# A change to a kernel

A Trainium2 kernel in raw Bass. Each change is traced through the code before it is run; then its result is given, and at the end why.

## The inputs

From the reference program:

~~~python
D_MODEL = 1024
BATCH = 1
SEQ = 512
DEPTH = 2
BLOCK_Q = 128
EPS = 1e-6
NEG_INF = -1e30
ROPE_THETA = 10000.0
MLA_HEADS = 8
MLA_Q_RANK = 256
MLA_KV_RANK = 128
MLA_NOPE = 64
MLA_ROPE = 32
MLA_QK = MLA_NOPE + MLA_ROPE
MLA_V = 64
SB_HEADS = 8
SB_DIM = 64
SB_WIDTH = SB_HEADS * SB_DIM
FOX_HEADS = 16
FOX_DIM = 64
FOX_WIDTH = FOX_HEADS * FOX_DIM
D_FF = ((8 * D_MODEL // 3 + 255) // 256) * 256
EVEN_IN = MLA_Q_RANK + MLA_KV_RANK + MLA_ROPE + 3 * SB_WIDTH
EVEN_OUT = MLA_HEADS * MLA_V + SB_WIDTH
ODD_IN = 3 * FOX_WIDTH + FOX_HEADS
ODD_OUT = FOX_WIDTH
DEPTH_2 = 1
N_MEM = 256
MLSTM_HEADS = 4
MLSTM_HEAD_DIM = D_MODEL // MLSTM_HEADS
MLSTM_DIM = MLSTM_HEADS * MLSTM_HEAD_DIM
MLSTM_CHUNK = 128
CONV_WIDTH = 4
SGU_GROUPS = 8
SGU_GROUP_DIM = D_MODEL // SGU_GROUPS
SGU_DIM = SGU_GROUPS * SGU_GROUP_DIM
SGU_CHUNK = 128
N_BRANCH = 2
IN_WIDTHS = (2 * MLSTM_DIM, MLSTM_DIM, MLSTM_DIM, MLSTM_HEADS, MLSTM_HEADS, SGU_DIM, SGU_DIM, N_BRANCH * D_MODEL)
def setup_inputs(seed=0):
    out = dict(first_inputs(seed))
    for name, value in second_inputs(seed + 1).items():
        if name != "x":
            out[name + "_2"] = value
    return out
def setup_inputs(seed=0):
    import zlib
    import numpy as np
    out = dict(_drawn_inputs(seed))
    spreads = {}
    factors = {'l0_mla_q_a_norm': 3.482,
     'l0_mla_q_norm': 2.677,
     'l0_mla_k_norm': 2.927,
     'norm_mix_g_2': 4.083,
     'b_gate_2': 8.0,
     'conv_b_2': 35.214,
     'mh_norm_g_2': 8.0,
     'sgu_norm_g_2': 5.923,
     'b_s_2': 5.2,
     'norm_x_g_2': 8.0,
     'norm_mem_g_2': 8.0,
     'norm_moe_g_2': 3.078,
     'b_rg_2': 29.988,
     'b_re_2': 19.912,
     'norm_f_g_2': 7.947}
    for name, (base, spread) in spreads.items():
        noise = np.random.default_rng([zlib.crc32(name.encode()), seed]).standard_normal(out[name].shape)
        drawn = base * np.exp(spread * noise) if base else spread * noise
        out[name] = __import__('jax').numpy.asarray(drawn.astype(out[name].dtype))
    for name, factor in factors.items():
        out[name] = (out[name] * factor).astype(out[name].dtype)
    return out
~~~

## The kernel

This version passes the check below. Parts that the changes do not touch are left out, as marked.

~~~python
from contextlib import ExitStack
import numpy as np
import concourse.bass as bass
from concourse import mybir
F32 = mybir.dt.float32
I32 = mybir.dt.int32
F32R = mybir.dt.float32r
U32 = mybir.dt.uint32
ALU = mybir.AluOpType
ACT = mybir.ActivationFunctionType
AX = mybir.AxisListType.X
P = 128
S = 512
NT = S // P
D = 1024
KD = D // P
# ... lines 17 to 20 left out
SLOT = 4096
NS = 3
PIECE = 2048
# ... lines 24 to 28 left out
QK = NOPE + RO
MH = 8
# ... lines 31 to 41 left out
G8 = 8
NE = 32
# ... lines 44 to 50 stand in the diff
        self.h, self.l, self.high_f = high, low, high.bitcast(F32)
    def __getitem__(self, at):
        return Pair(self.h[at], self.l[at])
class Chain:
    def __init__(self, eng, sem):
        self.eng, self.sem, self.n = eng, sem, 0
    def mark(self, ins):
        self.n += 1
        ins.then_inc(self.sem, 1)
# ... lines 60 to 68 left out
def kernel_body(nc, I, out):
# ... lines 70 to 72 left out
    def sb(name, shape, dt=F32):
        return ctx.enter_context(nc.sbuf_tensor(name, shape, dt))
    def sem(name):
        return ctx.enter_context(nc.semaphore(name))
    with ctx:
        def sb_twice(name, shape):
            plain = sb(name, shape)
            at = nc.sbuf_base - 4 * int(np.prod(shape[1:]))
            return plain, nc.alloc_sbuf_tensor_at(name + "_parts", shape, F32R, offset=at)
        ident = sb("ident", [P, P])
# ... lines 83 to 85 left out
        rank1 = sb("rank1", [P, P])
# ... lines 87 to 90 left out
        eidx = sb("eidx", [P, NE])
# ... lines 92 to 114 left out
        actT, actR = sb_twice("actT", [P, KD, S])
# ... lines 116 to 120 left out
        def area(base, off, *shape, dt=F32):
            n = int(np.prod(shape))
            assert base + off + n <= free, (off, n, free - base)
            at = (base + off, n, dt == F32R)
            if at not in placed:
                placed[at] = nc.alloc_sbuf_tensor_at(f"area{len(placed)}", [P, n], dt, offset=arena + 4 * (base + off))
            v = placed[at][:, :]
            if len(shape) == 2:
                v = v.rearrange("p (a b) -> p a b", b=shape[1])
            if len(shape) == 3:
                v = v.rearrange("p (a b c) -> p a b c", b=shape[1], c=shape[2])
            return v
# ... lines 133 to 139 left out
        def moe(off, *shape):
            return area(NS * SLOT + NMB * 2 * MP, off, *shape)
        ps = ctx.enter_context(nc.psum_tensor("ps", [P, NBANK, BANK], F32))
# ... lines 143 to 169 left out
        s_pt, s_pe = sem("s_pt"), sem("s_pe")
# ... lines 171 to 179 stand in the diff
        q_ms, q_mr, q_dg, q_mt, q_mh = (sem(n) for n in ("q_ms", "q_mr", "q_dg", "q_mt", "q_mh"))
        l_ws, l_me = sem("l_ws"), sem("l_me")
        b_sc, b_t1, b_sp, b_m1, b_w, b_m2 = (sem(n) for n in ("b_sc", "b_t1", "b_sp", "b_m1", "b_w", "b_m2"))
# ... lines 183 to 196 stand in the diff
            counts[s.name] = b + n
# ... lines 198 to 206 left out
        class Weights:
            def __init__(self, loads, kt, n, runs, last=True):
# ... lines 209 to 217 left out
                for i, (k0, k1) in enumerate(self.cuts):
                    b = len(pieces) % 2
                    used = (mm, self.m0 + runs) if last and i == len(self.cuts) - 1 else (pu, use(pu, 1) + 1)
# ... lines 221 to 223 left out
            def product(self, pe, operands, dst, free, need=None, mid=None):
                for i, (k0, k1) in enumerate(self.cuts):
                    pe.wait_ge(w_lo, self.at + i + 1)
# ... lines 227 to 244 left out
        def high(eng, p):
# ... lines 246 to 251 left out
            else:
                eng.activation(w.h, raw, ACT.Copy).then_inc(w_hi, 1)
        def low(dve, p):
            raw, _, w, _ = pieces[p]
            dve.wait_ge(w_hi, p + 1)
            dve.tensor_tensor(w.l, raw, w.high_f, ALU.subtract).then_inc(w_lo, 1)
# ... lines 258 to 288 left out
        class Groups:
# ... lines 290 to 302 left out
            def wait_free(self, eng, g):
                if self.held[g]:
                    other, at = self.held[g]
                    if other.freed[at][0]:
                        eng.wait_ge(*other.freed[at])
# ... lines 308 to 313 left out
        class Norm:
# ... lines 315 to 322 left out
            def chunk_act(self, act, k):
# ... lines 324 to 327 left out
                act.activation(low_x.h[:, k, :], xT[:, k, :], ACT.Copy, scale=self.g(k)).then_inc(n_hi, 1)
# ... lines 329 to 368 left out
        def norm_stage(src, dst, gain, tiles, buf, early=None):
# ... lines 370 to 474 left out
        def take_act(act, src, dst, scale=1.0):
# ... lines 476 to 478 left out
        def plain_stage(jobs, gr, norm, norm_job, norm_g, split, meet=True):
            order = [job for job, _, _, _ in jobs]
# ... lines 481 to 518 left out
        def out_stage(src, wts, gain, row=True, before=None, ready=None):
# ... lines 520 to 526 left out
            first = jobs[0].w.at
# ... lines 528 to 578 left out
        def product_stage(oT, need, first, wts, gain, row=True):
# ... lines 580 to 608 left out
        def ffn(norm, before, wg, wu, wd, gain, row=True):
# ... lines 610 to 618 left out
            for c0, c1 in runs:
# ... lines 620 to 628 left out
                for h in range(2):
                    for a, b in ((k0, mid), (mid, k1)):
                        jobs.append((Cols(gr, g, gu[:, a - k0:, :], S,
                                          [(kpc(wd[a * P:b * P, h * 512:h * 512 + 512]), 0)], kt=b - a,
                                          more=b < k1, past=a > k0), "down" if b == k1 else "more", (h, a)))
# ... lines 634 to 720 left out
        class Attention:
# ... lines 722 to 833 left out
            def dve(self, dve, ch, v):
                units, mlstm, length = self.units, self.mlstm, self.length
                last = 4 <= v < units + 4 and len(self.vb) > 1
# ... lines 837 to 1059 left out
        def angles_dve(dve, ch):
# ... lines 1061 to 1065 left out
            magic = 1.5 * 2.0 ** 23
# ... lines 1067 to 1106 left out
        if on(1):
# ... lines 1108 to 1182 left out
            def l0_act(act, ch):
# ... lines 1184 to 1225 left out
                for n in range(2 * NT):
# ... lines 1227 to 1230 left out
                    dst = head_sq[:, n % 2, 0:MH * QK] if n < NT else (
# ... lines 1232 to 1383 left out
            Pb2, PT2, T1 = work(3072, 4, 512), work(5120, 2, 512), work(6144, 4, 512)
# ... lines 1385 to 1420 left out
            def sb_copy(act, u):
                if 0 <= u < U0:
# ... lines 1423 to 1426 left out
                    act.activation(PT2[:, u % 2, 0:L], ps[:, 5, 0:L], ACT.Copy).then_inc(b_pe, 1)
# ... lines 1428 to 1435 left out
            def sb_less(dve, ch, u, scanned):
                if 0 <= u < U0:
                    p = Pb2[:, u % 4, 0:causal(u)]
                    ch.wait(scanned)
                    dve.tensor_tensor(p, sb_bank(u), p, ALU.subtract).then_inc(b_w, 1)
# ... lines 1441 to 1512 left out
        nothing = maskz[:, 0:256].rearrange("p (o c) -> p o c", o=1).to_broadcast([P, 4, 256])
# ... lines 1514 to 1520 stand in the diff
            FW = 65
            PAIR = 4 * NT * FW
            fox_qk = work(A0, KD * PAIR).rearrange("p (a w b t c) -> p a w b t c", a=KD, w=2, b=2, t=NT)
# ... lines 1524 to 1560 left out
            def fp_act(act, ch):
                n = 0
                fsp.start(act)
                for job, R, j in qk_jobs:
# ... lines 1565 to 1567 left out
                    for t in range(NT):
# ... lines 1569 to 1572 left out
                        act.activation(head_rows(R, t, j), job.src(t).rearrange("p (a b c) -> p a b c", b=2, c=64),
                                       ACT.Copy, scale=rx[:, t:t + 1]).then_inc(ea, 1)
# ... lines 1575 to 1636 left out
            def fp_po(po, ch):
# ... lines 1638 to 1640 left out
                for which, R in enumerate((FQr, FKr)):
# ... lines 1642 to 1644 left out
                    po.tensor_tensor(s_, s_, nhalf[:, :].to_broadcast([P, nn]), ALU.pow).then_inc(rsd, 1)
# ... lines 1646 to 1658 left out
            first, to = [], 2 * PIECE * (1 - len(pieces) % 2)
# ... lines 1660 to 1667 left out
        if on(5):
# ... lines 1669 to 1938 left out
            def mg_dve(dve, ch):
# ... lines 1940 to 1944 left out
                def finish(n, j, t):
                    kind, half, bcol = spec[j][1:]
# ... lines 1947 to 2009 left out
            def mg_po(po, ch):
                po.wait_ge(q_rd, 1)
                ch(po.tensor_scalar(st[:, 0:16], st[:, 0:16], 1.0 / DH, EPS, ALU.mult, ALU.add))
                po.tensor_tensor(st[:, 0:16], st[:, 0:16], nhalf[:, :].to_broadcast([P, 16]), ALU.pow).then_inc(q_rt, 1)
# ... lines 2014 to 2017 left out
                po.tensor_tensor(ss[:, 0:4], ss[:, 0:4], nhalf[:, :].to_broadcast([P, 4]), ALU.pow).then_inc(q_vr, 1)
# ... lines 2019 to 2023 left out
                po.tensor_tensor(ss[:, 4:6], ss[:, 4:6], nhalf[:, :].to_broadcast([P, 2]), ALU.pow).then_inc(q_mr, 1)
# ... lines 2025 to 2028 left out
        if on(6):
# ... lines 2030 to 2058 left out
            first, to = [], 2 * PIECE * (1 - len(pieces) % 2)
# ... lines 2060 to 2066 left out
        if on(7):
            NR, NPB = 5, 4
            PB = NR * SLOT
# ... lines 2070 to 2092 stand in the diff
            ROW = early_work(1808, NT, NE)
            T32 = early_work(1936, 2 * NT, NE)
            LT = early_work(2192, S)
# ... lines 2096 to 2098 left out
            extra = early_work(2752, NE)
            before_e = early_work(2784, NE)
            shift = early_work(2816, NE)
            row0 = early_work(2848, NE)
# ... lines 2103 to 2110 stand in the diff
            gt = Groups(8, "X")
            for g in range(8):
                gt.freed[g] = norm.freed if g == 1 else (None, 0)
            m_lt, m_lg, m_as, m_rk, m_e1, m_e2 = (sem(n) for n in ("m_lt", "m_lg", "m_as", "m_rk", "m_e1", "m_e2"))
            m_xt, m_id, m_is, m_fin, m_sel = (sem(n) for n in ("m_xt", "m_id", "m_is", "m_fin", "m_sel"))
# ... lines 2116 to 2121 stand in the diff
            def first_of(dve, ch, oh, vals, m, n, tmpv):
                ch(dve.tensor_reduce(m, vals, AX, ALU.max))
                ch(dve.tensor_tensor(oh, vals, b3(m, n), ALU.is_equal))
                ch(dve.tensor_tensor(oh, oh, desc[:, NE - n:NE].rearrange("p (o c) -> p o c", o=1
                                                                          ).to_broadcast([P, NT, n]), ALU.mult))
                ch(dve.tensor_reduce(tmpv, oh, AX, ALU.max))
# ... lines 2128 to 2152 stand in the diff
                        to = ps[:, 2 + 2 * (t % 3) + c, j * P:j * P + P]
                        pe.matmul(to, low_x.h[:, 4 * c + j, t * P:t * P + P], identR[:, :], start=True, stop=False)
                        m = pe.matmul(to, low_x.l[:, 4 * c + j, t * P:t * P + P], identR[:, :], start=False, stop=True)
                m.then_inc(m_xt, 1)
            def router_pe(pe):
# ... lines 2158 to 2179 left out
                wide = P + NE
                pe.matmul(ps[:, 0, 0:wide], tri[:, :], flat, start=True, stop=False)
                for d in range(1, NT + 1):
                    m = pe.matmul(ps[:, 0, NE * d:wide], ones[:, :], flat[:, 0:wide - NE * d], start=False, stop=(d == NT))
# ... lines 2184 to 2190 stand in the diff
                                      start=(t == 0), stop=(t == NT - 1))
                    m.then_inc(m_fr, 1)
                turn_rows(pe, 0)
            def first_rows_act(act):
                for c in range(2):
                    act.wait_ge(m_fr, c + 1)
                    act.activation(XR[0][:, c * 512:c * 512 + 512], ps[:, 2 + c, :], ACT.Copy).then_inc(m_fe, 1)
            def router_act(act, ch):
                act.activation(identR[:, :], ident[:, :], ACT.Copy).then_inc(m_id, 1)
# ... lines 2200 to 2212 left out
                act.activation(s1[:, 5, :], s1[:, 5, :], ACT.Exp).then_inc(m_e2, 1)
            def router_dve(dve, ch):
                norm.sums_dve(dve, gt, 1)
# ... lines 2216 to 2222 stand in the diff
                    ch.mark(dve.scalar_tensor_tensor(out=LG[:, t, :],
# ... lines 2224 to 2229 left out
                T1 = T32[:, 0:NT, :]
# ... lines 2231 to 2241 left out
                first_of(dve, ch, A2[:, NT:2 * NT, :], T1, m2, NE, w_)
                dve.tensor_tensor(As[:, 0:NT, :], A2[:, 0:NT, :], A2[:, NT:2 * NT, :], ALU.add).then_inc(m_as, 1)
                dve.tensor_tensor(s1[:, 5, :], m2, m1, ALU.subtract).then_inc(m_e1, 1)
# ... lines 2245 to 2265 stand in the diff
                for k in range(2):
# ... lines 2267 to 2274 left out
                ch(dve.tensor_scalar(s1[:, 7, :], s1[:, 5, :], 1.0, None, ALU.add))
                ch(dve.tensor_tensor(s1[:, 6, :], s1[:, 6, :], s1[:, 7, :], ALU.mult))
                ch(dve.reciprocal(gate[:, 0, :], s1[:, 6, :]))
# ... lines 2278 to 2284 stand in the diff
                                     ALU.is_lt))
                ch(dve.tensor_reduce(val[0:1, 1:1 + NOVER], h1, AX, ALU.add))
                ch(dve.tensor_scalar(val[0:1, 1:1 + NOVER], val[0:1, 1:1 + NOVER], NE - 1.0, None, ALU.min))
                dve.tensor_copy(ft[0:1, :], val[0:1, :]).then_inc(m_done, 1)
            def ex_po(po, ch):
# ... lines 2290 to 2293 left out
                po.wait_ge(zeroed, 16 * len(blocks_to_zero))
                for k in range(2):
                    for t in range(NT):
                        po.indirect_dma_start(
                            out=xs, out_offset=bass.IndirectOffsetOnAxis(ap=rowu[:, k * NT + t:k * NT + t + 1], axis=0),
                            in_=xn[:, t, :], in_offset=None).then_inc(m_sc, 16)
# ... lines 2300 to 2306 stand in the diff
                    act.wait_ge(x_use, p - NPB + 1)
                act.activation(w.h, raw, ACT.Copy).then_inc(x_hi, 1)
            def split_low(dve, p):
# ... lines 2310 to 2408 stand in the diff
                    for q in range(NOVER):
                        nest.enter_context(eng.If(n_over > q))
# ... lines 2411 to 2534 stand in the diff
            fsq = area(0, 8 * D, D)
            y = area(0, 9 * D, NT, D)
# ... lines 2537 to 2556 left out
            def fin_dve(dve, ch):
# ... lines 2558 to 2561 left out
                for t in range(NT):
                    for k in range(2):
# ... lines 2564 to 2566 left out
                        if k == 0:
                            dve.wait_ge(tr, trf + t + 1)
                            rows = ps[:, 2 * t:2 * t + 2, :]
                        else:
                            rows = y[:, t, :].rearrange("p (b c) -> p b c", b=2)
# ... lines 2572 to 2598 left out
        def run(eng, which, chain):
            ch = Chain(eng, chain)
            met = 0
            for n, st_ in enumerate(stages):
                if which == 3:
                    for at, dst, src, s in late:
                        if at == n:
                            eng.dma_start(dst, src).then_inc(s, 16)
# ... lines 2607 to 2625 left out
        def _(sp):
            def small_rows():
                for dst, src in crows[NROW:]:
                    sp.dma_start(dst, src).then_inc(c_row, 16)
# ... lines 2630 to 2632 left out
            for c, (loads, kt, n, _) in enumerate(chunks):
                if c >= NS:
                    sp.wait_ge(w_lo, chunks[c - NS][3])
                v = ring[c % NS][:, :kt * n].rearrange("p (k c) -> p k c", c=n)
                for src, c0 in loads:
                    with nc.allow_non_contiguous_dma(reason="narrow weights: gates and router"):
                        sp.dma_start(v[:, :, c0:c0 + src.shape[2]], src).then_inc(w_full[c % NS], 16)
# ... lines 2640 to 2645 left out
                if FIRST_ZERO <= c < FIRST_ZERO + len(blocks_to_zero):
                    if c == FIRST_ZERO:
                        sp.wait_ge(c_id, 1)
# ... lines 2649 to 2651 left out
            assert len(chunks) >= FIRST_ZERO + len(blocks_to_zero)
            if on(7):
                def load(i, e):
# ... lines 2655 to 2666 stand in the diff
                sp.wait_ge(m_done, 1)
                sp.wait_ge(m_gt, 2)
# ... lines 2669 to 2687 stand in the diff
                for t in range(NT):
                    sp.wait_ge(xsd, last_x[1] + t + 1)
                    sp.dma_start(out[0, t * P:(t + 1) * P, :], y[:, t, :]).then_inc(out_s, 16)
            sp.wait_ge(out_s, 16 * NT)
# ... lines 2692 to 2715 left out
~~~

## The check

Each version is built for the chip and then run in the instruction-level simulator with its race detector on. The run must end, and the outputs must be finite and agree with the reference within bounds. A version can fail by a data race, a semaphore race, a deadlock, NaN or inf, wrong values, a read of memory that it has not written, or a refusal by the build. The simulator fills memory that was never written with NaN and refuses most reads of bytes that still belong to an earlier tile. The race detector takes semaphore waits and drains, with what follows from them, as order. Queue order serves between TensorE's matmuls and transposes, except in the row-tile case below; on another engine it does not order a compute instruction's write after an earlier compute instruction's read, whatever the distance. It also counts as data races, when nothing orders them, two engines on one PSUM bank and 32-partition quadrant, reads included; two matmuls from different row tiles of one tiling mode into one bank and quadrant; and two Pool instructions in which different Q7 cores both read or both write the same 16 partitions, the cores being counted from each operand's start partition. A wait on an engine's compute instruction covers its earlier compute instructions. Most reads of SBUF or PSUM bytes last written under another tensor's name are refused, padding included.

## Change 1, to the kernel above

~~~diff
--- before.py
+++ after.py
@@ -44,7 +44,9 @@
 NGR = 4
 EPG = NE // NGR
 EF = 512
-NOVER = 7
+BL = 64
+NOVER = 15
+NROWS = 3072
 START, END = 1, 7
 class Pair:
     def __init__(self, high, low):
@@ -171,9 +173,9 @@
         s_o, s_on = sem("s_o"), sem("s_on")
         s_nm, s_oh, s_ol = sem("s_nm"), sem("s_oh"), sem("s_ol")
         s_pr, s_pre = sem("s_pr"), sem("s_pre")
-        s_t1, s_sp, s_m1, s_w, s_m2 = sem("s_t1"), sem("s_sp"), sem("s_m1"), sem("s_w"), sem("s_m2")
+        s_t1 = sem("s_t1")
         out_s = sem("out_s")
-        f_ab, f_ln, f_sum, f_cum, f_ct = (sem(n) for n in ("f_ab", "f_ln", "f_sum", "f_cum", "f_ct"))
+        f_ab, f_ln, f_sum, f_cum = (sem(n) for n in ("f_ab", "f_ln", "f_sum", "f_cum"))
         i_in, i_ct = sem("i_in"), sem("i_ct")
         q_hs, q_rd, q_rt, q_hn = (sem(n) for n in ("q_hs", "q_rd", "q_rt", "q_hn"))
         q_vs, q_vr, q_vn, q_wt, q_wm, q_mix = (sem(n) for n in ("q_vs", "q_vr", "q_vn", "q_wt", "q_wm", "q_mix"))
@@ -183,14 +185,14 @@
         b_ex, b_pt, b_pe, b_o, b_on = (sem(n) for n in ("b_ex", "b_pt", "b_pe", "b_o", "b_on"))
         h_hi, h_rk, h_sq, h_rd, h_sum, h_inv = (sem(n) for n in ("h_hi", "h_rk", "h_sq", "h_rd", "h_sum", "h_inv"))
         m_gxh, m_gxl, m_gt = sem("m_gxh"), sem("m_gxl"), sem("m_gt")
-        m_si, m_hb, m_tr, m_hh, m_hl = sem("m_si"), sem("m_hb"), sem("m_tr"), sem("m_hh"), sem("m_hl")
+        m_si, m_hb, m_tr, m_hh = sem("m_si"), sem("m_hb"), sem("m_tr"), sem("m_hh")
         m_o, m_st = sem("m_o"), sem("m_st")
         x_hi, x_lo, x_use = sem("x_hi"), sem("x_lo"), sem("x_use")
         g_in = [sem(f"g_in{j}") for j in range(8)]
         g_use = sem("g_use")
         if on(7):
-            obuf = nc.dram_tensor("expert_rows", [(NE + NOVER) * P, D], F32, kind="Internal").ap()
-            xs = nc.dram_tensor("expert_inputs", [(NE + NOVER) * P, D], F32, kind="Internal").ap()
+            obuf = nc.dram_tensor("expert_rows", [NROWS, D], F32, kind="Internal").ap()
+            xs = nc.dram_tensor("expert_inputs", [NROWS, D], F32, kind="Internal").ap()
         counts = {}
         def use(s, n):
             b = counts.get(s.name, 0)
@@ -1514,7 +1516,7 @@
         FIRST_ZERO = 10
         blocks_to_zero = []
         if on(7):
-            blocks_to_zero = [(xs, n) for n in range(NE + NOVER)] + [(obuf, n) for n in range(NE, NE + NOVER)]
+            blocks_to_zero = [(xs, n) for n in range(NROWS // P)] + [(obuf, n) for n in range(NE * BL // P, NROWS // P)]
         if on(2):
             norm, split = ffn(norm, split, I["l0_w_gate"], I["l0_w_up"], I["l0_w_down"], G_A1, False)
         if on(3):
@@ -2070,23 +2072,23 @@
             EX = PB + NPB * 2 * PIECE
             def moe(off, *shape):
                 return area(EX, off, *shape)
-            def moe_parts(high, low, *shape):
-                return Pair(*(area(EX, off, *shape, dt=F32R) for off in (high, low)))
             def early_work(off, *shape):
                 return area(3 * SLOT, off, *shape)
             raws = ring + [area(0, i * SLOT, SLOT) for i in range(NS, NR)]
             XR = [moe(0, D), moe(D, D)]
             HS = moe(2048, 512)
             HB = moe(2560, 512)
-            HT = moe_parts(3072, 3584, 4, P)
+            HT = moe(3072, 4, P)
+            US = moe(3584, 512)
             OB = moe(4096, D)
-            s1 = early_work(3712, 16, NT)
+            s1 = early_work(3920, 16, NT)
             gate = rinv[:, :].rearrange("p (k t) -> p k t", k=2)
             identR = area(PB + 2 * 2 * PIECE, 0, P, dt=F32R)
             gfin = moe(0, D)
-            x_halves = actR[:, :, :].rearrange("p (b a) s -> p b (a s)", b=4)
-            XT = [Pair(*(x_halves[:, 2 * b + i, :].rearrange("p (k s) -> p k s", s=P) for i in range(2)))
-                  for b in range(2)]
+            def pair_of_blocks(v, i):
+                return v[:, 4 * i:4 * i + 4, :].rearrange("p a s -> p (a s)").rearrange(
+                    "p (b k c) -> p b k c", b=2, k=KD)
+            XT = [pair_of_blocks(actR, i) for i in range(2)]
             LG = early_work(1024, NT, NGR + NE)
             A2 = early_work(1168, 2 * NT, NE)
             As = early_work(1424, NT + 1, NE)
@@ -2103,8 +2105,9 @@
             val = early_work(2880, 16)
             hits = early_work(2912, NOVER, NE)
             xn = area(4 * SLOT, 0, NT, D)
-            chosen = early_work(3136, NT, P)
-            first_rank = early_work(3648, NT)
+            chosen = early_work(3392, NT, P)
+            chosen_by_block = early_work(3392, 2 * NT, BL)
+            first_rank = early_work(3904, NT, 2)
             rowu = sb("rowu", [P, 2 * NT], U32)
             rw = Weights([(kpc(I["w_rg_2"][0]), 0), (kpc(I["w_re_2"][0]), NGR)], KD, P, 1)
             split.w.append(rw)
@@ -2116,6 +2119,7 @@
             m_fr, m_fe = sem("m_fr"), sem("m_fe")
             m_xn, m_row, m_done, m_sc = sem("m_xn"), sem("m_row"), sem("m_done"), sem("m_sc")
             m_xr = [sem("m_xr0"), sem("m_xr1")]
+            m_gl, m_gs, m_ul, m_us, m_dn, m_hz = (sem(n) for n in ("m_gl", "m_gs", "m_ul", "m_us", "m_dn", "m_hz"))
             w_raw = w_moe + [sem(f"w_raw{i}") for i in range(NS, NR)]
             def b3(v, n):
                 return v.rearrange("p (a o) -> p a o", o=1).to_broadcast([P, v.shape[1], n])
@@ -2128,25 +2132,23 @@
                 ch(dve.tensor_tensor(oh, oh, b3(tmpv, n), ALU.is_equal))
             order = [(0, 0), (0, 1)]
             for n in range(NE):
-                order += ([(0, 2), (1, 0), (1, 1)] if n == 0 else
-                          [(n + 1, 0), (n, 2), (n + 1, 1)] if n + 1 < NE else [(n, 2)])
+                order += [(n + 1, 0), (n + 1, 1), (n, 2)] if n + 1 < NE else [(n, 2)]
             for n in range(NE, NE + NOVER):
                 order += [(n, j) for j in range(3)]
             place_of = {m: i for i, m in enumerate(order)}
-            def pieces_of(n, j):
-                i = place_of[n, j]
-                return 2 * i, 2 * i + 1
-            def used(n, j):
-                return pieces_of(n, j)[1] + 1
+            def piece(n, j, half):
+                return 4 * n + 2 * j + half
+            def rows_of(n):
+                return n // 2 if n < NE else NE // 2 + n - NE
+            def side_of(n):
+                return n % 2 if n < NE else 0
             def raw_matrix(i):
                 return raws[i % NR].rearrange("p (k c) -> p k c", c=(EF, EF, D)[order[i][1]])
             def split_of(p):
-                w = raw_matrix(p // 2)
-                kt = w.shape[1] // 2
+                w = raw_matrix(place_of[p // 4, p % 4 // 2])
                 at = 2 * PIECE * (p % NPB)
                 h = p % 2
-                return w[:, kt * h:kt * h + kt, :], Pair(*(area(PB, at + o, kt, w.shape[2], dt=F32R)
-                                                           for o in (0, PIECE)))
+                return w[:, 4 * h:4 * h + 4, :], Pair(*(area(PB, at + o, 4, EF, dt=F32R) for o in (0, PIECE)))
             def rows_pe(pe, t):
                 for c in range(2):
                     for j in range(4):
@@ -2184,7 +2186,7 @@
                 m.then_inc(m_rk, 1)
             def first_rows_pe(pe):
                 pe.wait_ge(m_xn, NT)
-                pe.wait_ge(m_sel, NT)
+                pe.wait_ge(m_sel, 1)
                 for c in range(2):
                     for t in range(NT):
                         m = pe.matmul(ps[:, 2 + c, :], chosen[:, t, :], xn[:, t, c * 512:c * 512 + 512],
@@ -2216,7 +2218,7 @@
                 dve.wait_ge(mm, rw.m0 + 1)
                 dve.tensor_copy(LT[0:NGR + NE, :], ps[0:NGR + NE, 0, :]).then_inc(m_lt, 1)
                 ch.mark(dve.memset(As[:, NT, :], 0.0))
-                ch.mark(dve.tensor_scalar(row0, eidx[:, :], float(P), -1.0, ALU.mult, ALU.add))
+                ch.mark(dve.tensor_scalar(row0, eidx[:, :], float(BL), -1.0, ALU.mult, ALU.add))
                 dve.wait_ge(m_lg, 1)
                 norm.wait_col(dve)
                 for t in range(NT):
@@ -2245,21 +2247,25 @@
                 split_low(dve, 0)
                 dve.wait_ge(m_rk, 1)
                 RK = ps[:, 0, 0:P].rearrange("p (t e) -> p t e", t=NT)
-                ch(dve.tensor_tensor(first_rank, RK[:, :, 0], As[:, 0:NT, 0], ALU.mult))
-                for t in range(NT):
-                    dve.tensor_scalar(chosen[:, t, :], rank1[:, :], first_rank[:, t:t + 1], None,
-                                      ALU.is_equal).then_inc(m_sel, 1)
+                ch(dve.tensor_tensor(first_rank, RK[:, :, 0:2], As[:, 0:NT, 0:2], ALU.mult))
+                wide = [P, 2 * NT, BL]
+                dve.tensor_tensor(chosen_by_block,
+                                  rank1[:, 0:BL].rearrange("p (o s) -> p o s", o=1).to_broadcast(wide),
+                                  first_rank.rearrange("p t b -> p (t b)").rearrange("p (a o) -> p a o", o=1
+                                                                                    ).to_broadcast(wide),
+                                  ALU.is_equal).then_inc(m_sel, 1)
                 cnt = ps[:, 0, P:P + NE]
-                ch(dve.tensor_scalar(extra, cnt, P + 0.5, None, ALU.is_gt))
-                ch(dve.scalar_tensor_tensor(out=extra, in0=cnt, scalar=2 * P + 0.5, in1=extra, op0=ALU.is_gt, op1=ALU.add))
-                ch(dve.scalar_tensor_tensor(out=extra, in0=cnt, scalar=3 * P + 0.5, in1=extra, op0=ALU.is_gt, op1=ALU.add))
+                magic = 1.5 * 2.0 ** 23
+                ch(dve.tensor_scalar(extra, cnt, 1.0 / BL, -1.0 / BL - 0.5 + 0.5 / BL, ALU.mult, ALU.add))
+                ch(dve.tensor_scalar(extra, extra, magic, magic, ALU.add, ALU.max))
+                ch(dve.tensor_scalar(extra, extra, magic, None, ALU.subtract))
                 ch(dve.tensor_tensor_scan(before_e, ones[:, 0:NE], extra, 0.0, ALU.mult, ALU.add))
                 ch.mark(dve.tensor_tensor(ROW, RK, row0.rearrange("p (o e) -> p o e", o=1).to_broadcast([P, NT, NE]),
                                           ALU.add))
                 ch(dve.tensor_tensor(shift, before_e, extra, ALU.subtract))
                 ch(dve.tensor_tensor(shift, shift, eidx[:, :], ALU.subtract))
-                ch(dve.tensor_scalar(shift, shift, float(P), float((NE - 1) * P), ALU.mult, ALU.add))
-                ch(dve.scalar_tensor_tensor(out=T1, in0=RK, scalar=P + 0.5,
+                ch(dve.tensor_scalar(shift, shift, float(BL), float((NE - 1) * BL), ALU.mult, ALU.add))
+                ch(dve.scalar_tensor_tensor(out=T1, in0=RK, scalar=BL + 0.5,
                                             in1=shift.rearrange("p (o e) -> p o e", o=1).to_broadcast([P, NT, NE]),
                                             op0=ALU.is_gt, op1=ALU.mult))
                 ch(dve.tensor_tensor(ROW, ROW, T1, ALU.add))
@@ -2278,7 +2284,6 @@
                 ch.mark(dve.tensor_tensor(gate[:, 1, :], gate[:, 0, :], s1[:, 5, :], ALU.mult))
                 h1 = hits[0:1, :, :]
                 wide = [1, NOVER, NE]
-                ch.mark(dve.memset(val[:, 8:16], 0.0))
                 ch.mark(dve.tensor_copy(val[:, 0:1], before_e[:, NE - 1:NE]))
                 ch(dve.tensor_tensor(h1, before_e[0:1, :].rearrange("p (o c) -> p o c", o=1).to_broadcast(wide),
                                      rank1[0:1, 0:NOVER].rearrange("p (q o) -> p q o", o=1).to_broadcast(wide),
@@ -2300,7 +2305,7 @@
                     po.memset(em[:, k:k + 1], 0.0).then_inc(m_is, 1)
             def split_high(act, p):
                 raw, w = split_of(p)
-                i = p // 2
+                i = place_of[p // 4, p % 4 // 2]
                 if p % 2 == 0:
                     act.wait_ge(w_raw[i % NR], 16 * (i // NR + 1))
                 if p >= NPB:
@@ -2310,99 +2315,104 @@
                 raw, w = split_of(p)
                 dve.wait_ge(x_hi, p + 1)
                 dve.tensor_tensor(w.l, raw, w.high_f, ALU.subtract).then_inc(x_lo, 1)
-            def turn_rows(pe, n):
-                if n:
-                    pe.wait_ge(m_xr[n % 2], 16 * (n // 2 + n % 2))
+            def turn_rows(pe, m):
+                if m:
+                    pe.wait_ge(m_xr[m % 2], 16 * (m // 2 + m % 2))
                 else:
                     pe.wait_ge(m_fe, 2)
                 for half in range(2):
-                    if n:
-                        pe.wait_ge(m_gxl, 2 * (n - 1) + half + 1)
+                    if m:
+                        pe.wait_ge(m_gxl, 2 * (m - 1) + half + 1)
                     for j in range(4):
-                        m = pe.transpose(ps[:, 2 + half, j * P:j * P + P],
-                                         XR[n % 2].rearrange("p (s k) -> p k s", k=KD)[:, 4 * half + j, :], ident[:, :])
-                    m.then_inc(m_gt, 1)
-            def cols_high(act, n):
+                        t = pe.transpose(ps[:, 2 + half, j * P:j * P + P],
+                                         XR[m % 2].rearrange("p (s k) -> p k s", k=KD)[:, 4 * half + j, :], ident[:, :])
+                    t.then_inc(m_gt, 1)
+            def turned_rows(half, sides):
+                return ps[:, 2 + half, :].rearrange("p (k b s) -> p b k s", k=4, b=2)[:, 0:sides]
+            def cols_high(act, m, sides=2):
                 for half in range(2):
-                    act.wait_ge(m_gt, 2 * n + half + 1)
-                    act.activation(XT[n % 2].h[:, 4 * half:4 * half + 4, :],
-                                   ps[:, 2 + half, :].rearrange("p (k s) -> p k s", k=4), ACT.Copy).then_inc(m_gxh, 1)
-            def cols_low(dve, n):
+                    act.wait_ge(m_gt, 2 * m + half + 1)
+                    act.activation(XT[m % 2][:, 0:sides, 4 * half:4 * half + 4, 0:BL], turned_rows(half, sides),
+                                   ACT.Copy).then_inc(m_gxh, 1)
+            def cols_low(dve, m, sides=2):
                 for half in range(2):
-                    dve.wait_ge(m_gxh, 2 * n + half + 1)
-                    d = XT[n % 2][:, 4 * half:4 * half + 4, :]
-                    dve.tensor_tensor(d.l, ps[:, 2 + half, :].rearrange("p (k s) -> p k s", k=4), d.high_f,
-                                      ALU.subtract).then_inc(m_gxl, 1)
-            def three(pe, dst, a, b, first, last):
-                pe.matmul(dst, a.h, b.h, start=first, stop=False)
-                pe.matmul(dst, a.l, b.h, start=False, stop=False)
-                return pe.matmul(dst, a.h, b.l, start=False, stop=last)
+                    dve.wait_ge(m_gxh, 2 * m + half + 1)
+                    k = slice(4 * half, 4 * half + 4)
+                    dve.tensor_tensor(XT[m % 2][:, 0:sides, k, BL:P], turned_rows(half, sides),
+                                      XT[m % 2][:, 0:sides, k, 0:BL].bitcast(F32), ALU.subtract).then_inc(m_gxl, 1)
             def up(pe, n, j, half):
-                p = pieces_of(n, j)[half]
-                if half == 0:
-                    if j == 0:
-                        pe.wait_ge(m_gxl, 2 * n + (2 if n else 1))
-                        if n:
-                            pe.wait_ge(m_si, n)
-                    elif n:
-                        pe.wait_ge(m_hb, n)
-                if n == 0 and j == 0 and half:
-                    pe.wait_ge(m_gxl, 2)
+                if half == 0 and n:
+                    pe.wait_ge(*((m_gs, n) if j == 0 else (m_us, n)))
+                if j == 0:
+                    pe.wait_ge(m_gxl, 2 * rows_of(n) + half + 1)
+                p = piece(n, j, half)
                 pe.wait_ge(x_lo, p + 1)
-                w = split_of(p)[1]
+                x, w = XT[rows_of(n) % 2], split_of(p)[1]
                 for k in range(4):
-                    m = three(pe, ps[:, 4 + j, :], XT[n % 2][:, 4 * half + k, :], w[:, k, :],
-                              half == 0 and k == 0, half == 1 and k == 3)
+                    pe.matmul(ps[:, 4 + j, :], x[:, side_of(n), 4 * half + k, :], w.h[:, k, :],
+                              start=(half == 0 and k == 0), stop=False)
+                    m = pe.matmul(ps[:, 4 + j, :], x[:, side_of(n), 4 * half + k, :], w.l[:, k, :],
+                                  start=False, stop=(half == 1 and k == 3))
                 m.then_inc(x_use, 1)
+            def gate_low(act, n):
+                act.wait_ge(x_use, piece(n, 0, 1) + 1)
+                if n:
+                    act.wait_ge(m_hb, n)
+                act.activation(HS[0:BL, :], ps[BL:P, 4, :], ACT.Copy).then_inc(m_gl, 1)
+            def gate_sum(dve, n):
+                dve.wait_ge(m_gl, n + 1)
+                dve.tensor_tensor(HS[0:BL, :], ps[0:BL, 4, :], HS[0:BL, :], ALU.add).then_inc(m_gs, 1)
+            def silu(act, n):
+                act.wait_ge(m_gs, n + 1)
+                act.activation(HS[0:BL, :], HS[0:BL, :], ACT.Silu).then_inc(m_si, 1)
+            def up_low(act, n):
+                act.wait_ge(x_use, piece(n, 1, 1) + 1)
+                if n:
+                    act.wait_ge(m_hb, n)
+                act.activation(US[0:BL, :], ps[BL:P, 5, :], ACT.Copy).then_inc(m_ul, 1)
+            def gated(dve, n):
+                dve.wait_ge(m_ul, n + 1)
+                dve.tensor_tensor(US[0:BL, :], ps[0:BL, 5, :], US[0:BL, :], ALU.add).then_inc(m_us, 1)
+                dve.wait_ge(m_us, n + 1)
+                dve.wait_ge(m_si, n + 1)
+                if n:
+                    dve.wait_ge(m_tr, n)
+                dve.tensor_tensor(HB[0:BL, :], HS[0:BL, :], US[0:BL, :], ALU.mult).then_inc(m_hb, 1)
             def turn(pe, n):
                 pe.wait_ge(m_hb, n + 1)
                 if n:
-                    pe.wait_ge(m_hl, n)
+                    pe.wait_ge(m_hh, n)
+                else:
+                    pe.wait_ge(m_hz, 1)
                 for j in range(4):
                     m = pe.transpose(ps[:, 1, j * P:j * P + P], HB.rearrange("p (s k) -> p k s", k=4)[:, j, :],
                                      ident[:, :])
                 m.then_inc(m_tr, 1)
-            def down(pe, n, half):
-                p = pieces_of(n, 2)[half]
-                if half == 0:
-                    pe.wait_ge(m_hl, n + 1)
-                    if n:
-                        pe.wait_ge(m_o, 2 * n)
-                pe.wait_ge(x_lo, p + 1)
-                w = split_of(p)[1]
-                for k in range(2):
-                    for c in range(2):
-                        m = three(pe, ps[:, 6 + c, :], HT[:, 2 * half + k, :], w[:, k, c * 512:c * 512 + 512],
-                                  half == 0 and k == 0, half == 1 and k == 1)
-                m.then_inc(x_use, 1)
-            def silu(act, n):
-                act.wait_ge(x_use, used(n, 0))
-                if n:
-                    act.wait_ge(m_hb, n)
-                act.activation(HS, ps[:, 4, :], ACT.Silu).then_inc(m_si, 1)
-            def gated(dve, n):
-                dve.wait_ge(x_use, used(n, 1))
-                dve.wait_ge(m_si, n + 1)
-                if n:
-                    dve.wait_ge(m_tr, n)
-                dve.tensor_tensor(HB, HS, ps[:, 5, :], ALU.mult).then_inc(m_hb, 1)
-            def turned_high(act, n):
+            def turned_copy(act, n):
                 act.wait_ge(m_tr, n + 1)
                 if n:
-                    act.wait_ge(x_use, used(n - 1, 2))
-                act.activation(HT.h, ps[:, 1, :].rearrange("p (k s) -> p k s", k=4), ACT.Copy).then_inc(m_hh, 1)
-            def turned_low(dve, n):
-                dve.wait_ge(m_hh, n + 1)
-                dve.tensor_tensor(HT.l, ps[:, 1, :].rearrange("p (k s) -> p k s", k=4), HT.high_f,
-                                  ALU.subtract).then_inc(m_hl, 1)
+                    act.wait_ge(m_dn, n)
+                act.activation(HT, ps[:, 1, :].rearrange("p (k s) -> p k s", k=4), ACT.Copy).then_inc(m_hh, 1)
+            def down(pe, n):
+                pe.wait_ge(m_hh, n + 1)
+                if n:
+                    pe.wait_ge(m_o, 2 * n)
+                i = place_of[n, 2]
+                pe.wait_ge(w_raw[i % NR], 16 * (i // NR + 1))
+                w = raw_matrix(i)
+                for k in range(4):
+                    for c in range(2):
+                        m = pe.matmul(ps[:, 6 + c, :], HT[:, k, :], w[:, k, c * 512:c * 512 + 512],
+                                      start=(k == 0), stop=(k == 3))
+                m.then_inc(m_dn, 1)
             def store(act, n):
-                act.wait_ge(x_use, used(n, 2))
+                act.wait_ge(m_dn, n + 1)
                 if n:
                     act.wait_ge(m_st, n * 16)
                 for h in range(2):
-                    act.activation(OB[:, h * 512:h * 512 + 512], ps[:, 6 + h, :], ACT.Copy).then_inc(m_o, 1)
+                    act.activation(OB[0:BL, h * 512:h * 512 + 512], ps[0:BL, 6 + h, :], ACT.Copy).then_inc(m_o, 1)
                 act.wait_ge(m_o, n * 2 + 2)
-                act.dma_start(obuf[n * P:n * P + P, :], OB).then_inc(m_st, 16)
+                act.dma_start(obuf[n * BL:n * BL + BL, :], OB[0:BL, :]).then_inc(m_st, 16)
             def over(eng, body):
                 n_over = eng.value_load(ft[0:1, 0:1], min_val=0, max_val=NOVER)
                 with ExitStack() as nest:
@@ -2411,124 +2421,131 @@
                         body(q, NE + q)
             def expert_of(eng, q):
                 return eng.value_load(ft[0:1, 1 + q:2 + q], min_val=0, max_val=NE - 1)
-            main = 2 * 3 * NE
+            main = 4 * NE
             def ex_pe(pe, ch):
                 router_pe(pe)
                 first_rows_pe(pe)
                 for j in range(2):
                     for half in range(2):
                         up(pe, 0, j, half)
-                turn(pe, 0)
-                down(pe, 0, 0)
-                turn_rows(pe, 1)
-                down(pe, 0, 1)
                 for half in range(2):
                     up(pe, 1, 0, half)
-                turn_rows(pe, 2)
+                turn(pe, 0)
                 for half in range(2):
                     up(pe, 1, 1, half)
+                down(pe, 0)
+                turn_rows(pe, 1)
                 for n in range(1, NE):
                     if n + 1 < NE:
-                        up(pe, n + 1, 0, 0)
+                        for half in range(2):
+                            up(pe, n + 1, 0, half)
                     turn(pe, n)
                     if n + 1 < NE:
-                        up(pe, n + 1, 0, 1)
-                    down(pe, n, 0)
-                    if n + 2 < NE:
-                        turn_rows(pe, n + 2)
-                    down(pe, n, 1)
+                        up(pe, n + 1, 1, 0)
+                    down(pe, n)
+                    if n % 2 == 0 and n + 2 < NE:
+                        turn_rows(pe, n // 2 + 1)
                     if n + 1 < NE:
-                        for half in range(2):
-                            up(pe, n + 1, 1, half)
+                        up(pe, n + 1, 1, 1)
                 pe.wait_ge(m_done, 1)
                 def body(q, n):
-                    turn_rows(pe, n)
+                    turn_rows(pe, rows_of(n))
                     for j in range(2):
                         for half in range(2):
                             up(pe, n, j, half)
                     turn(pe, n)
-                    for half in range(2):
-                        down(pe, n, half)
+                    down(pe, n)
                 over(pe, body)
             def ex_act(act, ch):
                 router_act(act, ch)
                 first_rows_act(act)
                 cols_high(act, 0)
+                gate_low(act, 0)
                 split_high(act, 4)
                 silu(act, 0)
                 split_high(act, 5)
+                up_low(act, 0)
                 split_high(act, 6)
-                turned_high(act, 0)
                 split_high(act, 7)
+                split_high(act, 8)
+                gate_low(act, 1)
+                turned_copy(act, 0)
+                split_high(act, 9)
+                silu(act, 1)
+                split_high(act, 10)
+                store(act, 0)
                 cols_high(act, 1)
-                split_high(act, 8)
-                split_high(act, 9)
-                cols_high(act, 2)
-                split_high(act, 10)
                 for n in range(1, NE):
-                    p = 6 * n + 5
-                    store(act, n - 1)
-                    silu(act, n)
-                    for q in range(p, p + 6):
+                    p = 4 * n + 7
+                    more = n + 1 < NE
+                    up_low(act, n)
+                    for q in range(p, p + 2):
                         if q < main:
                             split_high(act, q)
-                        if q == p + 2:
-                            turned_high(act, n)
-                        if q == p + 4 and n + 2 < NE:
-                            cols_high(act, n + 2)
-                store(act, NE - 1)
+                    if more:
+                        gate_low(act, n + 1)
+                    turned_copy(act, n)
+                    if p + 2 < main:
+                        split_high(act, p + 2)
+                    if more:
+                        silu(act, n + 1)
+                    if p + 3 < main:
+                        split_high(act, p + 3)
+                    store(act, n)
+                    if n % 2 == 0 and n + 2 < NE:
+                        cols_high(act, n // 2 + 1)
                 act.wait_ge(m_st, 16 * NE)
                 act.wait_ge(m_done, 1)
                 def body(q, n):
-                    cols_high(act, n)
-                    p = pieces_of(n, 0)[0]
+                    cols_high(act, rows_of(n), 1)
                     for i in range(4):
-                        split_high(act, p + i)
+                        split_high(act, 4 * n + i)
+                    gate_low(act, n)
                     silu(act, n)
-                    for i in range(4, 6):
-                        split_high(act, p + i)
-                    turned_high(act, n)
+                    up_low(act, n)
+                    turned_copy(act, n)
                     store(act, n)
                     act.wait_ge(m_st, 16 * (n + 1))
                 over(act, body)
                 act.activation(mx[:, 0:1], mx[:, 0:1], ACT.Copy).then_inc(m_fin, 1)
             def ex_dve(dve, ch):
                 router_dve(dve, ch)
+                dve.memset(HB[BL:P, :], 0.0).then_inc(m_hz, 1)
                 cols_low(dve, 0)
                 dve.wait_ge(m_is, 1)
                 split_low(dve, 2)
                 split_low(dve, 3)
                 dve.wait_ge(m_is, 2)
+                gate_sum(dve, 0)
                 split_low(dve, 4)
                 gated(dve, 0)
-                turned_low(dve, 0)
-                split_low(dve, 5)
-                split_low(dve, 6)
-                split_low(dve, 7)
+                for p in range(5, 9):
+                    split_low(dve, p)
+                gate_sum(dve, 1)
+                split_low(dve, 9)
+                split_low(dve, 10)
                 cols_low(dve, 1)
-                split_low(dve, 8)
-                split_low(dve, 9)
-                cols_low(dve, 2)
-                split_low(dve, 10)
                 for n in range(1, NE):
-                    p = 6 * n + 5
-                    for q in range(p, p + 6):
+                    p = 4 * n + 7
+                    gated(dve, n)
+                    for q in range(p, p + 2):
                         if q < main:
                             split_low(dve, q)
-                        if q == p:
-                            gated(dve, n)
-                        if q == p + 1:
-                            turned_low(dve, n)
-                        if q == p + 4 and n + 2 < NE:
-                            cols_low(dve, n + 2)
+                    if n + 1 < NE:
+                        gate_sum(dve, n + 1)
+                    if p + 2 < main:
+                        split_low(dve, p + 2)
+                    if n % 2 == 0 and n + 2 < NE:
+                        cols_low(dve, n // 2 + 1)
+                    if p + 3 < main:
+                        split_low(dve, p + 3)
                 dve.wait_ge(m_done, 1)
                 def body(q, n):
-                    cols_low(dve, n)
-                    p = pieces_of(n, 0)[0]
-                    for i in range(6):
-                        split_low(dve, p + i)
+                    cols_low(dve, rows_of(n), 1)
+                    for i in range(4):
+                        split_low(dve, 4 * n + i)
+                    gate_sum(dve, n)
                     gated(dve, n)
-                    turned_low(dve, n)
                 over(dve, body)
             stage(ex_pe, ex_act, ex_dve, ex_po, False)
             gbuf = area(0, 0, 8, D)
@@ -2655,12 +2672,13 @@
                     j = order[i][1]
                     src = I[("w1_2", "w3_2", "w2_2")[j]][0, bass.ds(e, 1)].rearrange("o (p k) c -> p (o k) c", p=P)
                     if i >= NR:
-                        sp.wait_ge(x_lo, 2 * (i - NR) + 2)
+                        n, kind = order[i - NR]
+                        sp.wait_ge(*((m_dn, n + 1) if kind == 2 else (x_lo, piece(n, kind, 1) + 1)))
                     sp.dma_start(raw_matrix(i), src).then_inc(w_raw[i % NR], 16)
-                def load_rows(n):
-                    if n >= 2:
-                        sp.wait_ge(m_gt, 2 * (n - 1))
-                    sp.dma_start(XR[n % 2], xs[n * P:n * P + P, :]).then_inc(m_xr[n % 2], 16)
+                def load_rows(m, first_row, rows):
+                    if m >= 2:
+                        sp.wait_ge(m_gt, 2 * (m - 1))
+                    sp.dma_start(XR[m % 2][0:rows, :], xs[first_row:first_row + rows, :]).then_inc(m_xr[m % 2], 16)
                 sp.wait_ge(w_lo, chunks[-1][3])
                 for i in range(NS):
                     load(i, order[i][0])
@@ -2669,19 +2687,21 @@
                 load(3, order[3][0])
                 load(5, order[5][0])
                 sp.wait_ge(m_sc, 16 * 2 * NT)
-                load_rows(1)
+                load_rows(1, P, P)
                 load(4, order[4][0])
-                load_rows(2)
+                load_rows(2, 2 * P, P)
                 for i in range(6, 3 * NE):
-                    if (i - NR) % 3 == 0 and (i - NR) // 3 + 2 < NE:
-                        load_rows((i - NR) // 3 + 2)
-                    load(i, order[i][0])
+                    n, kind = order[i]
+                    m = n // 2 + 1
+                    if kind == 0 and n % 2 == 0 and m < NE // 2:
+                        load_rows(m, m * P, P)
+                    load(i, n)
                 sp.wait_ge(m_done, 1)
                 n_over = sp.value_load(ft[0:1, 0:1], min_val=0, max_val=NOVER)
                 with ExitStack() as nest:
                     for q in range(NOVER):
                         nest.enter_context(sp.If(n_over > q))
-                        load_rows(NE + q)
+                        load_rows(NE // 2 + q, (NE + q) * BL, BL)
                         e = expert_of(sp, q)
                         for j in range(3):
                             load(3 * (NE + q) + j, e)
~~~

### Trace

1. Hunks in order.
- Constants: BL=64, NOVER 7→15, NROWS=3072.
- Semaphores: s_sp, s_m1, s_w, s_m2, f_ct, m_hl go; m_gl, m_gs, m_ul, m_us, m_dn, m_hz come.
- obuf/xs have 3072 rows; the zeroing list changes.
- Areas: HT becomes plain F32, US is new, s1 and chosen move, first_rank is doubled; XT packs high and low as 64+64 columns.
- order/piece: only w1 and w3 are split.
- Router: block size 64, ceiling by `magic`.
- Expert bodies: two experts per row tile (banks 2,3), gate in bank 4, up in bank 5, turn in bank 1, down in banks 6,7.
- Engine schedules and the SP load order.

2. Space in early_work (4096 floats of slot 3). `hits` 2912+15·32=3392. `chosen` 3392+512=3904. `first_rank` 3904+8=3912. `s1` 3920+64=3984. No overlap. `chosen_by_block` has the same start, count and dtype as `chosen`, so `placed` returns one tensor and the names agree. In moe: HS 2048, HB 2560, HT 3072, US 3584, OB 4096, contiguous and disjoint. `val` has 16 columns; 0 and 1:16 are written on partition 0, so the dropped memset of 8:16 leaves no hole in `val[0:1, :]`.

3. Is the ceiling right? The constant is -1/64-0.5+0.5/64 = -0.5078. cnt=64 gives 0.492→0; 65 gives 0.508→1; 128 gives 1.492→1; 129 gives 1.508→2; 0 gives about -1, held at magic by `ALU.max`, so 0. Total overflow for 1024 assignments is at most floor(1023/64)=15=NOVER. Last row: (32+15)·64=3008, below 3072. An overflow row is RK-1+64e+64(excl-e)+31·64 = 2048+64·excl+(RK-1-64). Correct.

4. First pair. chosen[t] columns 0:64 compare rank1 with expert 0, 64:128 with expert 1, since index (t b) has b inner. That reproduces xs rows 0..127. m_sel rises once and PE waits for 1. Zero list: 24 xs blocks and obuf blocks 16..23, which are whole 128-row blocks.

5. XT. `pair_of_blocks(actR, i)` is 4·512=2048=2·8·128. `turned_rows` splits bank columns as k=4,b=2,s=64; b is the expert, because the transpose puts XR's partition on columns. ACT writes [P,2,4,64] high, DVE writes the matching low; three free dims, matching the three 3-D patterns the Trainium skill gives for the DVE's scalar-operand page's tensor-tensor layout. One PSUM input only. The stationary is 128 columns: high and low. Accumulating with w.h and w.l, rows 0:64 plus 64:128 give the full product.

6. Halves summed. `gate_low` copies ps[64:128] to HS[0:64]; ACT start partitions 64 and 0 are quadrant starts. `gate_sum` waits m_gl n+1 and adds ps[0:64]; `silu` waits m_gs n+1. HS reuse: `gate_low` waits m_hb n, so gated(n-1) has read. US likewise. Bank 4 refill: up(n,0) waits m_gs n; bank 5: up(n,1) waits m_us n, which follows ACT's read through m_ul. No collision. `gated` waits its own m_us before reading US, so the same-engine read after write is covered.

7. Is HB's upper half written before `turn` reads all 128 partitions? `dve.memset(HB[BL:P, :], 0.0)` raises m_hz and turn(0) waits on it; later gated calls write only 0:64. Same tensor name. HT then has zero columns 64:128. Bank 1: turn(n) waits m_hh n. HT: `turned_copy` waits m_dn n. Down is F32×F32 with w2 raw; k strides agree, since HB's column is 4s+k and w2 row is `(p k)`. Banks 6,7: down waits m_o 2n. OB: store waits m_st 16n.

8. Raw slots. order: 0(0,0) 1(0,1) 2(1,0) 3(1,1) 4(0,2) 5(2,0) 6(2,1) 7(1,2) 8(3,0) 9(3,1) 10(2,2) 11(4,0). Reload of slot: i=6 waits x_lo 4; i=9 waits m_dn 1 for (0,2); i=12 waits m_dn 2. x_lo covers ACT's read through x_hi; m_dn covers PE's direct read. Slot 3 overlaps chosen, but SP waits m_done and m_gt 2 first. Slot 4 is xn, loaded after m_sc.

9. Start-up for a cycle. PE: pieces 0..3, then 4,5 (m_gs 1), turn 0, 6,7 (m_us 1), down 0, turn_rows 1. ACT: gate_low 0 (x_use 2), sh4 (x_use 1), silu, sh5, up_low 0 (x_use 4), sh6..7, sh8 (x_use 5), gate_low 1 (x_use 6, m_hb 1), turned_copy 0, sh9, silu 1, sh10 (x_use 7), store 0, cols_high 1. DVE: gate_sum 0, sl4, gated 0, sl5..8, gate_sum 1, sl9, sl10, cols_low 1. sl8 needs sh8, hence up(1,0,0) with x_lo 5, given by sl4. gate_low 1 needs x_lo 6, given by sl5. silu 1 needs gate_sum 1, after sl8. All advance.

10. n=1: ACT p=11: up_low 1 (x_use 8), sh11, sh12 (x_use 9 = up(2,0,0), x_lo 9), gate_low 2, turned_copy 1, sh13, silu 2, sh14 (x_use 11), store 1. PE up(2,1,0) needs x_lo 11 from DVE after gated(1); down(1) needs m_hh 2. n=2: DVE's cols_low 2 precedes sl18; cols_high 2 follows store 2, needing down(2) and turn_rows(2), with up(3,1,0) at x_lo 15 already given. sh16 needs load 11, whose load_rows(3) waits m_gt 4 from turn_rows(1). No cycle. n=30: only piece 127 remains; n=31: none. turn_rows and cols reach m=15 on all three engines.

11. Row tiles: m_xr value 16(m//2+m%2) is 16 for m=1 and 2, 32 for m=3. Loads are 1, 2, then n=4..28 giving 3..15. XT[m%2] overwrite waits m_gt of turn_rows(m), after all ups of pair m-2 on PE. Bank 2/3 refill waits m_gxl of m-1.

12. Overflow: m=16+q continues the counts; only XR[0:64] is loaded, the upper rows hold earlier finite rows under the same name, and sides=1 ignores them. Pieces 4n..4n+3 need x_use up to 4n, all met. Raw indices 3(NE+q)+j match order. ACT waits m_st before the next body. The nest is 15 deep with 15 value_loads; whether the builder has registers for that is not printed.

13. gbuf reuses raw slots; m_fin is on ACT after store, which waited m_dn, so PE's raw reads are covered. Semaphores: six removed, six added. Other uses of the removed names would stand in left-out lines.

14. No fault follows from the printed lines. The riskiest new access is PE reading w2 straight from the raw ring, closed by `(m_dn, n + 1) if kind == 2`; the full-height read of HB is closed by m_hz. The remaining doubt is the build's handling of the deeper If nest. The forecast is a pass.

Verdict before the run: it passes the check (chance of passing: 77 in 100).

### Result

The version passed the check. It also gave the right result on a Trainium2 chip.

## Why change 1 passed

A near version read memory that it had not written, or went out of bounds:

~~~text
RuntimeError: Attempt to read data for sbuf tensor actT (id: 35) accessed memory that's potentially conflicting with
  - actT_parts_49 (line 83, 
~~~

From that version to this one:

~~~diff
--- before.py
+++ after.py
@@ -2090,5 +2090,4 @@
                     "p (b k c) -> p b k c", b=2, k=KD)
             XT = [pair_of_blocks(actR, i) for i in range(2)]
-            XT_high = [pair_of_blocks(actT, i) for i in range(2)]
             LG = early_work(1024, NT, NGR + NE)
             A2 = early_work(1168, 2 * NT, NE)
@@ -2341,5 +2340,5 @@
                     k = slice(4 * half, 4 * half + 4)
                     dve.tensor_tensor(XT[m % 2][:, 0:sides, k, BL:P], turned_rows(half, sides),
-                                      XT_high[m % 2][:, 0:sides, k, 0:BL], ALU.subtract).then_inc(m_gxl, 1)
+                                      XT[m % 2][:, 0:sides, k, 0:BL].bitcast(F32), ALU.subtract).then_inc(m_gxl, 1)
             def up(pe, n, j, half):
                 if half == 0 and n:
@@ -2691,4 +2690,5 @@
                 load_rows(1, P, P)
                 load(4, order[4][0])
+                load_rows(2, 2 * P, P)
                 for i in range(6, 3 * NE):
                     n, kind = order[i]
~~~

The easiest place to break was the low-half subtraction in `cols_low`. `sb_twice` gives the bytes of `actT` a second name, an F32R tensor named `actT_parts`. `cols_high` writes the high parts through `XT`, which is built from `actR`. `cols_low` must read those parts back as F32, and it reads `XT[m % 2][:, 0:sides, k, 0:BL].bitcast(F32)`: another dtype, but still the tensor that ACT wrote. The wait on `m_gxh` orders the write before the read.

The near version read `XT_high`, built from `actT`. Its message names a read of `actT` conflicting with `actT_parts_49`, which fits that operand. The message is cut off before any instruction, but no other differing line touches `actT` or `actT_parts`, and the version without that operand passed. The deciding rule is the check's: most reads of bytes last written under another tensor's name are refused. The message confirms it. Whether that read would harm a chip was not run.

The near version also lacked `load_rows(2, 2 * P, P)`. The loop starts after `(2, 0)`, so it first issues row tile 3. Tile 2 would never be loaded: `turn_rows(2)` waits for 16 on `m_xr[0]`, and `load_rows(4)` waits for `m_gt` 6, which needs that turn. By the code this would hang (not run).

The trace in hindsight. The forecast was right. Step 5 checked the shapes and the single PSUM input of the subtraction but never asked under which name the high half is read back, so the main risk stayed unexamined. Step 11 closes the other one: "Loads are 1, 2, then n=4..28 giving 3..15" recounts correctly.

Step 10 is false in "needs x_lo 11 from DVE after gated(1)": `split_low(dve, 10)` gives 11 before `cols_low(dve, 1)`, so before `gated(1)`. What `up(2,1,0)` needs from `gated(1)` is `m_us` 2. Step 3 is loose in "0 gives about -1": a count of 0 gives -0.508, which becomes -1 only when `magic` is added; the clamp to 0 holds.

Step 12's "15 value_loads" are those inside SP's nest, through `expert_of`; with the one for `n_over` before the nest SP makes 16, and each other engine that calls `over` makes one. The result settles its doubt about the deep `If` nest.

To carry over. When a change moves a high/low pair within storage that has two tensor names, check that every read goes through the name last written, with a bitcast where the dtype differs. When a prologue takes over iterations of a load loop, count that each row tile is loaded once.
